# A change to a kernel

A Trainium2 kernel in raw Bass. Each change is traced through the code before it is run; then its result is given, and at the end why.

## The inputs

From the reference program:

~~~python
D_MODEL = 1024
BATCH = 1
SEQ = 512
DEPTH = 2
HEAD_DIM = 64
GRID_W = 64
BLOCK = 128
NA_HEADS = 8
NA_ROW_K = 8
NA_COL_K = 16
SW_Q_HEADS = 8
SW_KV_HEADS = 2
SW_WINDOW = 128
DIFF_HEADS = 4
N_BRANCH = 3
BRANCH_W = 512
D_FF = 2816
ROPE_THETA = 10000.0
EPS = 1e-6
NEG = -1e30
A_W = NA_HEADS * HEAD_DIM
B_QW = SW_Q_HEADS * HEAD_DIM
B_KVW = SW_KV_HEADS * HEAD_DIM
C_QKW = 2 * DIFF_HEADS * HEAD_DIM
C_VW = DIFF_HEADS * 2 * HEAD_DIM
SPLIT_SIZES = (A_W, A_W, A_W, B_QW, B_KVW, B_KVW, C_QKW, C_QKW, C_VW, N_BRANCH * D_MODEL)
IN_COLS = sum(SPLIT_SIZES)
DEPTH_2 = 1
N_META = 16
NEG_INF = -1e30
SWA_WINDOW = 128
SWA_Q_HEADS = 8
SWA_KV_HEADS = 2
SWA_GROUP = SWA_Q_HEADS // SWA_KV_HEADS
FOX_HEADS = 8
LRU_WIDTH = D_MODEL // 2
LRU_BLOCKS = 8
LRU_BLOCK_DIM = LRU_WIDTH // LRU_BLOCKS
CONV_WIDTH = 4
LRU_C = 8.0
REL_BUCKETS = 32
REL_MAX_DIST = 128
D_FF_2 = ((-(-8 * D_MODEL // 3)) + 255) // 256 * 256
IN_COLS_2 = sum(SPLIT_SIZES_2)
_drawn_inputs = setup_inputs
def setup_inputs(seed=0):
    out = dict(first_inputs(seed))
    for name, value in second_inputs(seed + 1).items():
        if name != "x":
            out[name + "_2"] = value
    return out
def setup_inputs(seed=0):
    import zlib
    import numpy as np
    out = dict(_drawn_inputs(seed))
    spreads = {}
    factors = {'sw_sink': 8.0,
     'rel_bias_table_2': 3.363,
     'norm_mix_2': 4.657,
     'swa_sinks_2': 200.0,
     'conv_b_2': 3.486,
     'lru_b_r_2': 32.579,
     'lru_b_i_2': 8.0,
     'norm_ffn_2': 7.299}
    for name, (base, spread) in spreads.items():
        noise = np.random.default_rng([zlib.crc32(name.encode()), seed]).standard_normal(out[name].shape)
        drawn = base * np.exp(spread * noise) if base else spread * noise
        out[name] = __import__('jax').numpy.asarray(drawn.astype(out[name].dtype))
    for name, factor in factors.items():
        out[name] = (out[name] * factor).astype(out[name].dtype)
    return out
~~~

## The kernel

This version passes the check below. Parts that the changes do not touch are left out, as marked.

~~~python
import math
from contextlib import ExitStack
import numpy as np
import concourse.bass as bass
from concourse import mybir
F32 = mybir.dt.float32
F32R = mybir.dt.float32r
ALU = mybir.AluOpType
ACT = mybir.ActivationFunctionType
AX = mybir.AxisListType
MUL, ADD, SUB, MAX, MIN = ALU.mult, ALU.add, ALU.subtract, ALU.max, ALU.min
P = 128
# ... lines 13 to 15 left out
TW = 528
X0 = 16
NEG = -1e30
LOWEST = -3.0e38
# ... lines 20 to 34 left out
def consts():
    f = np.float32
    c = {}
    c["ident"] = np.eye(P, dtype=f)
    c["ones"] = np.ones((P, P), f)
    pos = np.arange(512, dtype=f)
    inv = (f(10000.0) ** (-np.arange(0, 64, 2, dtype=f) / f(64))).astype(f)
    ang = (pos[:, None] * inv[None, :]).astype(f)
# ... lines 43 to 53 stand in the diff
    c["mask_t"] = np.where(k1 <= q, 0.0, NEG).astype(f)
    return c
# ... lines 56 to 61 left out
PAIRED = np.concatenate([np.arange(64) + 64 * h for t in range(4) for h in (t, t + 4)])
def pack(x):
# ... lines 64 to 92 left out
    def cols(v):
        return v.reshape(-1, P).T
    for l in range(2):
        for name, src in (("f1pre", "ffn1_pre_g"), ("f1post", "ffn1_post_g"), ("mpre", "mix_pre_g"),
                          ("mpost", "mix_post_g"), ("f2pre", "ffn2_pre_g"), ("f2post", "ffn2_post_g"),
                          ("subg", "diff_subln_g")):
# ... lines 99 to 103 left out
    put("final", 2, cols(x["norm_final_2"]))
    put("sink", 2, np.broadcast_to(x["swa_sinks_2"][0], (P, 8)))
    par[0:8, PCOLS["foxb", 2]] = x["fox_forget_bias_2"][0]
    put("convw", 2, cols(x["conv_w_2"][0].reshape(-1)))
    put("convb", 2, cols(x["conv_b_2"][0]))
    put("br", 2, cols(x["lru_b_r_2"][0]))
    put("bi", 2, cols(x["lru_b_i_2"][0]))
    put("lam", 2, cols(x["lru_lambda_2"][0]))
    out["par"] = par
# ... lines 113 to 121 stand in the diff
            o = 64 * (b % 2)
            lw[i, b // 2, o:o + 64, o:o + 64] = x[name][0][b]
    out["lruw"] = np.ascontiguousarray(lw.transpose(2, 0, 1, 3)).reshape(P, 1024)
    d = np.arange(P)
    scaled = np.log(np.maximum(d, 1).astype(f) / f(16)) / f(math.log(128 / 16))
    bucket = np.where(d < 16, d, np.minimum(16 + (scaled * 16).astype(np.int32), 31))
    dist = d[:, None] + P - np.arange(2 * P)[None, :]
    out["sbias"] = np.full((8, P, 2 * P), NEG, f)
# ... lines 130 to 136 left out
class Signal:
    def __init__(self, handle):
        self.handle, self.n, self.at = handle, 0, {}
    def up(self, *events):
        self.n += 1
        for event in events:
            self.at[event] = self.n
        return self.handle, 1
    def land(self, event):
        self.n += 16
        self.at[event] = self.n
        return self.handle, 16
# ... lines 149 to 151 left out
    def wait_ge(self, signal, *event):
        if self.counted is None:
            return
        value = self.counted[signal][event]
        if self.passed.get(signal, 0) < value:
            self.passed[signal] = value
            self.e.wait_ge(signal.handle, value)
# ... lines 159 to 168 left out
        self.kind = tag[0]
        self.last = first + len(pieces) - 1
class Fill:
    def __init__(self, jobs, quota):
        self.jobs, self.quota = jobs, quota
        self.ends, self.now = [], []
        cum, done = 0, 0
# ... lines 176 to 188 left out
def layer_of(v):
    return {0: 0, 1: 0, 2: 0, 3: 1, 4: 1, 5: 1, 6: 2, 7: 2}[v]
PRE = [("f1pre", 0), ("mpre", 0), ("f2pre", 0), ("f1pre", 1), ("mpre", 1), ("f2pre", 1), ("mpre", 2), ("fpre", 2)]
POST = [("f1post", 0), ("mpost", 0), ("f2post", 0), ("f1post", 1), ("mpost", 1), ("f2post", 1)]
def plan():
# ... lines 194 to 200 left out
    for v in range(8):
# ... lines 202 to 217 left out
        base = 23 if blk2 else 22
# ... lines 219 to 224 left out
        def values(st, idx):
# ... lines 226 to 307 left out
class Units:
    def __init__(self, name, units, lag, per_pair):
        self.name, self.units, self.lag, self.per_pair = name, units, lag, per_pair
        self.n = len(units)
        self.wait = 5 if name == "B" else 2
# ... lines 313 to 329 stand in the diff
        at = [16512]
        where = {}
        def area(name, size):
            where[name] = at[0]
            at[0] += size
        def sb(name, shape, dt, offset):
            return nc.alloc_sbuf_tensor_at(name, list(shape), dt, offset=offset)
        for name, size in (("h", 8 * TW * 4), ("uh", 8 * TW * 4), ("ul", 8 * TW * 4), ("raw", 3 * 4096),
# ... lines 338 to 345 left out
        raw = sb("raw", [P, 3, 1024], F32, where["raw"])
        wh = sb("wh", [P, 4, 1024], F32R, where["split"])
        wl = sb("wl", [P, 4, 1024], F32R, where["split"] + 4 * 4096)
        tmp = sb("tmp", [P, 6, TW], F32, where["tmp"])
# ... lines 350 to 353 left out
        ident = sb("ident", [P, P], F32, where["ident"])
        ones = sb("ones", [P, P], F32, where["ones"])
        maskt = sb("maskt", [P, P], F32, where["maskt"])
        X = where["X"]
        gh = sb("gh", [P, FT, TW], F32R, X)
        gl = sb("gl", [P, FT, TW], F32R, X + FT * TW * 4)
        stk = sb("stk", [P, 12, TW], F32R, X)
        y_x = sb("y_x", [P, 8, TW], F32, X)
        lru = sb("lru", [P, 20, 532], F32, X)
        XV = X + 12 * TW * 4
        V = sb("V", [P, 5, 512], F32, XV)
        PT = sb("PT", [P, 5, 512], F32, XV + 10240)
        XG = XV + 20480
        gates = sb("gates", [P, 2, TW], F32, XG)
        macc = sb("macc", [P, 8, TW], F32, XG + 2 * TW * 4)
# ... lines 369 to 372 left out
        gate_v = sb("gate_v", [P, TW], F32, XV - 4 * X0)
        gate_p = sb("gate_p", [P, TW], F32, XV + 10240 - 4 * X0)
# ... lines 375 to 381 stand in the diff
        sbias = sb("sbias", [P, 2, 256], F32, XT)
        cumb = sb("cumb", [P, 2, TW], F32, XT)
        ci = sb("ci", [P, 5, 8], F32, XT + 4224)
        cumt = sb("cumt", [8, TW], F32, XT + 4384)
        assert NPAR * 4 + 256 <= 1280 and XT + 7168 + 256 <= X + 44 * TW * 4 <= nc.sbuf_usable_end
        PS = ctx.enter_context(nc.psum_tensor("PS", [P, 4096], F32))
        def bank(b, c0=0, c1=512):
            return PS[:, 512 * b + c0:512 * b + c1]
        HB = NPAR
# ... lines 391 to 395 left out
        def sm(k, i):
            c = 64 + (k % 8) * 16 + i
            return small[:, c:c + 1]
        GB = [gates[:, 0, :], gates[:, 1, :], gate_v[:, :], gate_p[:, :]] + [stkf[:, i, :] for i in range(8, 12)]
        def gate_buf(v, n, m):
# ... lines 401 to 407 stand in the diff
            return [s, s + 3], [(s + 1, s + 2), (s + 4, s + 5)]
        def slots_of(st, p):
# ... lines 410 to 420 left out
        def values_banks(v, st):
            return {1: 5, 2: 6, 3: 7, 4: 3} if st == "C" else {j: 3 + i for i, j in enumerate(tiles(v))}
# ... lines 423 to 428 stand in the diff
            which, v, st, p = tag
            if st == "C" and p == 1:
                return 1 if which == "q" else 0
            if st == "C":
                return 3 if which == "q" else 4
            if st == "B":
                return 2 if (which, p) == ("q", 0) else 4
            if (st, p) == ("F", 1):
                return 2 if which == "q" else 3
# ... lines 438 to 456 left out
        def half(c):
# ... lines 458 to 471 left out
        class S:
            mm = Signal(ctx.enter_context(nc.semaphore("s_dense")))
            sc = Signal(ctx.enter_context(nc.semaphore("s_scores")))
            tp = Signal(ctx.enter_context(nc.semaphore("s_transposed")))
            pv = Signal(ctx.enter_context(nc.semaphore("s_values")))
            st = Signal(ctx.enter_context(nc.semaphore("s_sums")))
            hi = Signal(ctx.enter_context(nc.semaphore("s_weights_hi")))
            aa = Signal(ctx.enter_context(nc.semaphore("s_act_dense")))
            ex = Signal(ctx.enter_context(nc.semaphore("s_exp")))
            pt = Signal(ctx.enter_context(nc.semaphore("s_probabilities_t")))
            an = Signal(ctx.enter_context(nc.semaphore("s_act_norm")))
            lo = Signal(ctx.enter_context(nc.semaphore("s_weights_lo")))
            dv = Signal(ctx.enter_context(nc.semaphore("s_dve_dense")))
            sx = Signal(ctx.enter_context(nc.semaphore("s_softmax")))
            dn = Signal(ctx.enter_context(nc.semaphore("s_dve_norm")))
            pl = Signal(ctx.enter_context(nc.semaphore("s_pool")))
            raw = [Signal(ctx.enter_context(nc.semaphore(f"s_raw{i}"))) for i in range(3)]
            x = [Signal(ctx.enter_context(nc.semaphore(f"s_x{i}"))) for i in range(8)]
            o = [Signal(ctx.enter_context(nc.semaphore(f"s_o{i}"))) for i in range(8)]
            tab = [Signal(ctx.enter_context(nc.semaphore(f"s_tab{i}"))) for i in range(4)]
            tb = [Signal(ctx.enter_context(nc.semaphore(f"s_tb{i}"))) for i in range(2)]
            par = Signal(ctx.enter_context(nc.semaphore("s_par")))
            id = Signal(ctx.enter_context(nc.semaphore("s_id")))
            on = Signal(ctx.enter_context(nc.semaphore("s_on")))
# ... lines 496 to 505 stand in the diff
            if job.kind in ("dn", "out"):
                return S.dn, "wr", job.tag[1], job.tag[2], c
            return S.dv, "ev", job.tag, c
        def stack_guard(v, st, which, p):
# ... lines 510 to 518 left out
        def tensor_program(E):
# ... lines 520 to 524 left out
            def mm(out, lhs, rhs, start, stop):
                return e.matmul(out, lhs, rhs, start=start, stop=stop, skip_group_check=True)
# ... lines 527 to 694 left out
            def values(v, st):
# ... lines 696 to 714 left out
            def values_turned(v, st):
                b = 6
                take(b, S.aa, "vv", v, st, 1)
                E.wait_ge(S.dv, "ev", ("t", v, st), len(JOBS["t", v, st].chunks) - 1)
                E.wait_ge(S.id, "id")
                for j in range(1, 5):
                    i = e.transpose(bank(b, P * (j - 1), P * j), tmp[:, 3, tokens(j)], ident[:, :])
                i.then_inc(*S.tp.up(("vv", v, st, 1)))
                if v == 6:
                    take(7, S.aa, "vv", v, st, 0)
                    i = e.transpose(bank(7, 0, P)[0:16, :], tmp[:, 3, 0:16], ident[:, :])
# ... lines 726 to 731 stand in the diff
                else:
                    segs, off = [(k0, k1)], 512 * b - k0
                for a, z in segs:
                    o = PS[:, off + a:off + z]
                    mm(o, stk[:, q, tokens(j)], stk[:, ka, a:z], True, False)
                    i = mm(o, stk[:, q, tokens(j)], stk[:, kb, a:z], False, True)
                i.then_inc(*done.up(*events))
            def attention(v, st, fill):
# ... lines 740 to 750 left out
                for n in range(A.n + A.lag + 4):
                    if n < A.n:
                        x, j, kts = A.units[n]
                        p, hh = pair_of(st, x)
                        E.wait_ge(S.dv, "stk", ("q", v, st, p))
                        E.wait_ge(S.kd[0 if st in "BS" else p % 2], "halves", ("k", v, st, 0 if st in "BS" else p))
                        qs, ks = slots_of(st, p)
# ... lines 758 to 786 left out
                            i = mm(bank(b, q, q + 1), oblf[:, x, X0 + P * q:X0 + P * q + P], ones[:, 0:1], True, True)
                        i.then_inc(*S.st.up(("c_sum", v, x)))
# ... lines 789 to 795 stand in the diff
                take(b, S.pt, "pt", v, st, u)
                if 0 in kts:
# ... lines 798 to 809 stand in the diff
                x, j, kts = A.units[u]
                vc = v_cols(st, x)
                for t in (tiles(v) if st in "CAF" else tiles(v)[-4:][:1] + tiles(v)[:-4]):
                    E.wait_ge(S.aa, "vv", v, st, t)
# ... lines 814 to 817 left out
                if j == 1:
                    if st == "C":
                        take(b, S.an, "c_out", v, x)
# ... lines 821 to 826 stand in the diff
            def merge(v, n, m):
                tag = ("g", v, n, m)
# ... lines 829 to 831 left out
            def mixer(v):
                begin(v, [JOBS["q", v, "C", 0], JOBS["k", v, "C", 0], JOBS["g", v, 2, 0]], JOBS["q", v, "C", 1],
                      JOBS["k", v, "C", 1])
                values(v, "C")
# ... lines 836 to 905 left out
        def scalar_program(E):
            e, cut = E.e, [0]
            def act(out, in_, f, scale=1.0, **more):
                return e.activation(out, in_, f, scale=scale, **more)
# ... lines 910 to 917 left out
            def square(kind, v, m, src, scale=1.0, c=None):
                cols = norm_cols(kind, v) if c is None else half(c)
# ... lines 920 to 923 left out
            def prepare(v, m, c=None):
                cols = cols_of(v) if c is None else half_operand(v, c)
# ... lines 926 to 1020 left out
            def out(v):
                last = 0 if v < 6 else 2
                cols = slice(X0, TW)
# ... lines 1024 to 1045 left out
            def tanh(v, n, m):
                job = JOBS["g", v, n, m]
                l = layer_of(v)
                bias = 0.0 if v >= 6 else par[:, HB + 24 * l + 8 * n + m:HB + 24 * l + 8 * n + m + 1]
                if v < 6:
                    E.wait_ge(S.dn, "hb", l)
                for c, (c0, cn) in enumerate(job.chunks):
                    g = gate_buf(v, n, m)[:, c0:c0 + cn]
                    E.wait_ge(S.dv, "ev", job.tag, c)
                    act(g, g, ACT.Tanh, scale=0.5, bias=bias).then_inc(*S.aa.up(("tanh", v, n, m, c)))
            def stack(tag):
                which, v, st, p = tag
                src, cols = tmp[:, temp_of(tag), :], cols_of(v) if which == "k" else slice(X0, TW)
                for c in range(len(JOBS[tag].chunks)):
                    E.wait_ge(S.dv, "ev", tag, c)
                if st in "CB":
                    E.wait_ge(S.rp[turn_of(tag) == 2], "roped", tag)
                E.wait_ge(*stack_guard(v, st, which, p))
# ... lines 1064 to 1070 stand in the diff
                    E.wait_ge(*before)
                E.wait_ge(S.dn, "rt", "pre", v)
                vb = values_banks(v, st)
                for j in tiles(v):
                    r = slice(0, 16 if j == 0 else P)
                    E.wait_ge(S.mm, "vv", v, st, j)
                    if j == 0:
                        E.wait_ge(S.dv, "zero")
                    act(V[r, j, :], bank(vb[j])[r], ACT.Copy, scale=small[r, 8 + j:9 + j]).then_inc(
                        *S.aa.up(("vv", v, st, j)))
            def values_turned(v, st, before):
                if before is not None:
                    E.wait_ge(*before)
                E.wait_ge(S.tp, "vv", v, st, 1)
                act(V[:, 1:5, 0:P], bank(6).rearrange("p (j d) -> p j d", d=P), ACT.Copy).then_inc(
                    *S.aa.up(("vv", v, st, 1)))
                if v == 6:
                    E.wait_ge(S.tp, "vv", v, st, 0)
                    E.wait_ge(S.dv, "zero")
                    act(V[0:16, 0, 0:P], bank(7, 0, P)[0:16], ACT.Copy).then_inc(*S.aa.up(("vv", v, st, 0)))
            def exponential(v, st, n):
                x, j, kts = ATT[st].units[n]
                if st == "C":
                    for s in range(2):
                        k = 2 * n + s
                        b = (2, 4, 5)[k % 3]
                        dst = tmp[:, n % 3, X0:TW] if s == 0 else GB[n % 4][:, X0:TW]
# ... lines 1098 to 1102 left out
                        total = small[:, 192 + n:193 + n] if s == 0 else sm(k, 2)
                        act(dst, bank(b), ACT.Exp, bias=sm(k, 1), accum_out=total).then_inc(
# ... lines 1105 to 1111 stand in the diff
                    sink = pcol("sink", layer_of(v), head_of(x))
                    act(sm(n, 4), sink, ACT.Exp, bias=sm(n, 1)).then_inc(*S.ex.up(("es", v, st, n)))
            def scaled(v, st, n):
# ... lines 1115 to 1121 stand in the diff
                A = ATT[st]
                x, j, kts = A.units[u]
                if u >= len(A.units) // (4 if st == "C" else 8):
                    E.wait_ge(S.pv, st, v, u - len(A.units) // (4 if st == "C" else 8))
                big = [i for i in kts if i > 0]
                b = 6 + u % 2
                if 0 in kts:
                    b0, c0 = (b, 384) if st == "S" else (2, 0)
                    E.wait_ge(S.tp, "pt" if st == "S" else "pt0", v, st, u)
                    E.wait_ge(S.dv, "zero")
# ... lines 1132 to 1139 stand in the diff
                A = ATT[st]
                x, j, kts = A.units[u]
                if st == "C":
                    if j == 4:
                        E.wait_ge(S.pv, st, v, u)
                        act(obf[:, x, X0:TW], bank(3), ACT.Copy)
# ... lines 1146 to 1148 left out
                if j == 4:
                    b = 3 if st == "F" else (3, 2)[x % 2]
                    E.wait_ge(S.pv, st, v, u)
                    if st == "F":
                        E.wait_ge(S.mm, "job", ("br", v, 0, 7), 0)
                    act(obh[rows, t, X0:TW], bank(b)[rows, :], ACT.Copy).then_inc(*S.an.up(("oh", v, st, x)))
# ... lines 1155 to 1234 left out
            def mixer_2(v):
# ... lines 1236 to 1269 left out
                for m in range(4):
                    for a, (name, row) in enumerate((("br", 8), ("bi", 12))):
                        for c, (c0, cn) in enumerate(C2):
                            E.wait_ge(S.st, "lg", m, a, c)
                            act(lru[:, row + m, c0:c0 + cn], bank(4 + c, 0, cn), ACT.Sigmoid,
                                bias=pcol(name, 2, m)).then_inc(*S.aa.up(("lg", m, a, c)))
# ... lines 1276 to 1329 left out
        def vector_program(E):
# ... lines 1331 to 1338 left out
            def gather(kind, v, m, c=None):
                if m == 0:
                    return
                cols = norm_cols(kind, v) if c is None else half(c)
# ... lines 1343 to 1350 left out
                events = [("gathered", kind, v, m, *mine)]
# ... lines 1352 to 1357 left out
            def low(v, m, c=None):
                cols = cols_of(v) if c is None else half_operand(v, c)
# ... lines 1360 to 1370 left out
            def boundary(v):
# ... lines 1372 to 1377 left out
                for c in range(2):
                    cols = half(c)
# ... lines 1380 to 1441 left out
                def up(job):
                    f = job.tag[2]
                    for c, (c0, cn) in enumerate(job.chunks):
                        E.wait_ge(S.mm, "job", job.tag, c)
                        E.wait_ge(S.pl, "z", v, f, c)
                        tt(tmp[:, 2 + f % 2, c0:c0 + cn], bank(job.banks[c], 0, cn), tmp[:, f % 2, c0:c0 + cn], MUL).then_inc(
                            *S.dv.up(("ev", job.tag, c)))
# ... lines 1449 to 1484 left out
            def lambdas():
                E.wait_ge(S.lv, "lv")
                lv = cumb[:, 0, 0:512].rearrange("p (l a k d) -> p l a k d", l=2, a=2, k=2)
# ... lines 1488 to 1492 left out
                e.tensor_reduce(small[:, 0:4].rearrange("p (l a) -> p l a", l=2), pr, AX.X, ADD).then_inc(*S.dn.up(("lv",)))
# ... lines 1494 to 1556 left out
            def tables(v):
# ... lines 1558 to 1560 left out
                E.wait_ge(S.tab[1], "sin", v)
                tt(sin[:, :], sin[:, :], rb[:, 0, X0:TW], MUL).then_inc(*S.dv.up(("tables", v)))
            def rope(job, v):
                tag, which = job.tag, job.kind
# ... lines 1565 to 1567 left out
                for dst, table in ((temp_of(tag), cos), (turn, sin)):
                    if dst == turn and turn in turned:
                        E.wait_ge(S.rp[turn == 2], "roped", turned[turn])
                    if which == "q":
                        i = stt(tmp[:, dst, xs], ps, 0.125, table[:, :], MUL, MUL)
                    else:
                        i = tt(tmp[:, dst, xs], ps, table[:, :], MUL)
                i.then_inc(*S.dv.up(("ev", tag, 0)))
                turned[turn] = tag
            def stack(tag):
                which, v, st, p = tag
                src, cols = tmp[:, temp_of(tag), :], cols_of(v) if which == "k" else slice(X0, TW)
                E.wait_ge(S.aa, "cp", tag)
# ... lines 1581 to 1587 stand in the diff
                i.then_inc(*S.dv.up(("stk", tag)))
                marks[tag] = cut[0]
            def maximum(v, st, n):
                x, j, kts = ATT[st].units[n]
                if st == "C":
                    for s in range(2):
                        k = 2 * n + s
                        E.wait_ge(S.sc, st, v, n, s)
                        e.tensor_reduce(sm(k, 1), bank((2, 4, 5)[k % 3]), AX.X, MAX, negate=True).then_inc(
                            *S.sx.up(("max", v, st, n, s)))
                    return
                k0, k1 = span_of(st, kts)
                if k0 == 0 and k1 == TW:
# ... lines 1601 to 1607 stand in the diff
                if st == "F":
                    E.wait_ge(S.aa, "ci")
                    E.wait_ge(S.tb[x % 2], "cum", x)
                    stt(ee, ps, ci[:, j, x:x + 1], cumb[:, x % 2, 0:k1], ADD, SUB).then_inc(*S.sx.up(("max", v, st, n)))
                    E.wait_ge(S.mt, "mt")
                    E.wait_ge(S.sx, "max", v, st, n)
                    dg = tmp[:, n % 4, k1 - P:k1]
                    tt(dg, dg, maskt[:, :], ADD).then_inc(*S.sx.up(("masked", v, st, n)))
                    E.wait_ge(S.sx, "masked", v, st, n)
                    e.tensor_reduce(sm(n, 1), ee, AX.X, MAX, negate=True).then_inc(*S.sx.up(("ng", v, st, n)))
# ... lines 1618 to 1626 stand in the diff
                    bias, floor = maskb[:, off:off + k1 - k0], pcol("sink", l, head_of(x))
                else:
                    E.wait_ge(S.tb[x % 2], "bias", x)
                    off = 256 - (k1 - k0)
                    bias, floor = sbias[:, x % 2, off:off + k1 - k0], pcol("sink", l, head_of(x))
                e.tensor_tensor_reduce(ee, ps, bias, 1.0, floor, ADD, MAX, sm(n, 0)).then_inc(*S.sx.up(("max", v, st, n)))
                E.wait_ge(S.sx, "max", v, st, n)
                ts(sm(n, 1), sm(n, 0), -1.0, None, MUL).then_inc(*S.sx.up(("ng", v, st, n)))
# ... lines 1635 to 1641 stand in the diff
                    tt(l, l, sm(n, 4), ADD).then_inc(*S.sx.up(("sum", v, st, n)))
                    E.wait_ge(S.sx, "sum", v, st, n)
# ... lines 1644 to 1647 left out
                ts(ee, ee, d, None, MUL).then_inc(*S.sx.up(("p", v, st, n)))
            def divide(v, n):
                k, c = 2 * n + 1, NLAM + layer_of(v)
                E.wait_ge(S.ex, "exp", v, "C", n, 1)
                e.reciprocal(sm(k, 3), sm(k, 2)).then_inc(*S.sx.up(("d", v, "C", n)))
                E.wait_ge(S.dn, "lambda")
                E.wait_ge(S.sx, "d", v, "C", n)
                ts(sm(k, 3), sm(k, 3), small[:, 192 + n:193 + n], par[:, c:c + 1], MUL, MUL).then_inc(
                    *S.sx.up(("lam", v, "C", n)))
            def combine(v, n):
                e0, e1 = tmp[:, n % 3, X0:TW], GB[n % 4][:, X0:TW]
                E.wait_ge(S.sx, "lam", v, "C", n)
                stt(e0, e1, sm(2 * n + 1, 3), e0, MUL, ADD).then_inc(*S.sx.up(("p", v, "C", n)))
# ... lines 1661 to 1715 left out
            def mixer(v):
                rstd(v)
                q, k = ("q", v, "C", 0), ("k", v, "C", 0)
                q1, k1 = ("q", v, "C", 1), ("k", v, "C", 1)
# ... lines 1720 to 1811 left out
                e.tensor_tensor_scan(cumt[:, :], ones_, z, 0.0, MUL, ADD).then_inc(*S.dv.up(("cum",)))
# ... lines 1813 to 1978 left out
        def gpsimd_program(E):
            e = E.e
            tt = e.tensor_tensor
            def ffn(v):
                for f in range(FT):
                    for c, (c0, cn) in enumerate(JOBS["gate", v, f].chunks):
                        z = tmp[:, f % 2, c0:c0 + cn]
                        E.wait_ge(S.aa, "silu", v, f, c)
                        tt(z, z, rb[:, 0, c0:c0 + cn], MUL).then_inc(*S.pl.up(("z", v, f, c)))
            def rotate(tag):
                E.wait_ge(S.dv, "ev", tag, 0)
                for a, o in ((32, 0), (0, 32), (96, 64), (64, 96)):
                    e.dma_start(tmp[o:o + 32, temp_of(tag), X0:TW], tmp[a:a + 32, turn_of(tag), X0:TW], accum_op=ADD).then_inc(
                        *S.rp[turn_of(tag) == 2].land(("roped", tag)))
            def merge(v, n, m, first):
                for c, (c0, cn) in enumerate(JOBS["br", v, n, m].chunks):
                    g = gate_buf(v, n, m)[:, c0:c0 + cn]
                    E.wait_ge(S.dv, "ev", ("br", v, first, m), c)
                    E.wait_ge(S.dv, "ev", ("br", v, n, m), c)
                    if n == (2 if v == 6 else 0):
# ... lines 1999 to 2018 stand in the diff
                rotate(("q", v, "C", 1))
                rotate(("k", v, "C", 1))
# ... lines 2021 to 2026 left out
                    if job.kind in "qk":
                        rotate(job.tag)
# ... lines 2029 to 2036 stand in the diff
                    merge(v, 0, m, 2)
            def bias(x):
# ... lines 2039 to 2042 left out
                e.dma_start(sbias[:, x % 2, :], T["sbias"][x]).then_inc(*S.tb[x % 2].land(("bias", x)))
            def sums(x):
# ... lines 2045 to 2048 left out
                E.wait_ge(S.rv, "cum")
                src = bass.AP(CUM.tensor, x * TW, [[0, P], [1, TW]])
                e.dma_start(cumb[:, x % 2, :], src).then_inc(*S.tb[x % 2].land(("cum", x)))
            def mixer_2(v):
# ... lines 2053 to 2055 left out
                E.wait_ge(S.dv, "cum")
                e.dma_start(CUM, cumt[:, :]).then_inc(*S.rv.land(("cum",)))
# ... lines 2058 to 2076 left out
        def sync_program(E):
            e, loaded = E.e, [0]
            def pieces(end):
                while loaded[0] < min(end, len(PIECES)):
                    p = loaded[0]
                    name, idx, k0, kn = PIECES[p]
                    src = T[name][idx]
                    if width(p) == 1024 and name in ("wv", "wv2"):
                        src = src.rearrange("p k n -> p (k n)")
                    else:
                        src = src[:, k0:k0 + kn, :].rearrange("p k n -> p (k n)")
# ... lines 2088 to 2091 left out
            def halves(tag):
                which, v, st, p = tag
                pieces(loaded_at(marks, tag))
                E.wait_ge(S.dv, "stk", tag)
                cols = cols_of(v)
                for hh in range(2):
                    own, other = slice(64 * hh, 64 * hh + 64), slice(64 - 64 * hh, 128 - 64 * hh)
                    for s in slots_of(st, p)[1][hh]:
                        e.dma_start(stk[other, s, cols].bitcast(F32), stk[own, s, cols].bitcast(F32)).then_inc(*S.kd[p % 2].land(("halves", tag)))
            e.dma_start(par[:, 0:NPAR], T["par"]).then_inc(*S.par.land(("par",)))
            e.dma_start(ident[:, :], T["c_ident"]).then_inc(*S.id.land(("id",)))
            e.dma_start(ones[:, :], T["c_ones"]).then_inc(*S.on.land(("on",)))
            for m in range(KT):
                e.dma_start(h[:, m, X0:TW], T["xt"][m]).then_inc(*S.x[m].land(("x", m)))
                if m in (0, 2, 4):
                    pieces(loaded[0] + 1)
            e.dma_start(cumb[:, 0, 0:512], T["lamv"]).then_inc(*S.lv.land(("lv",)))
            e.dma_start(maskt[:, :], T["c_mask_t"]).then_inc(*S.mt.land(("mt",)))
            for v in (1, 4):
                pieces(JOBS["q", v, "C", 0].first + 5)
                E.wait_ge(S.mm, "job", ("dn", v - 1, 7), 1)
                e.dma_start(cos[:, :], T["c_cos"]).then_inc(*S.tab[0].land(("cos", v)))
                e.dma_start(sin[:, :], T["c_sin"]).then_inc(*S.tab[1].land(("sin", v)))
                e.dma_start(maskb[:, :], T["c_mask_b"]).then_inc(*S.tab[2].land(("mask", v)))
                for p in range(4):
                    halves(("k", v, "C", p))
# ... lines 2118 to 2124 stand in the diff
                for p in range(4):
                    halves(("k", v, "A", p))
# ... lines 2127 to 2132 left out
            E.wait_ge(S.pv, "F", 6, 31)
            e.dma_start(lru[:, 18:20, 0:512], T["lruw"].rearrange("p (a n) -> p a n", a=2)).then_inc(*S.tab[3].land(("lw",)))
            pieces(len(PIECES))
            for m in range(KT):
                E.wait_ge(S.dn, "out", m)
                e.dma_start(OUT[m], tmp[:, m % 6, X0:TW]).then_inc(*S.o[m].land(("o", m)))
# ... lines 2139 to 2161 left out
            sync_program(Seat(e, counted))
def program(nc, arrays):
# ... lines 2164 to 2170 stand in the diff
    from concourse.bass_utils import run_bass_kernel_spmd as _run
    arrays = pack({k: _np.asarray(v) for k, v in inputs.items()})
# ... lines 2173 to 2176 left out
    return _np.ascontiguousarray(o.reshape(D, 512).T).reshape(1, 512, D)
~~~

## The check

Each version is built for the chip and then run in the instruction-level simulator with its race detector on. The run must end, and the outputs must be finite and agree with the reference within bounds. A version can fail by a data race, a semaphore race, a deadlock, NaN or inf, wrong values, a read of memory that it has not written, or a refusal by the build. The simulator fills memory that was never written with NaN and refuses most reads of bytes that still belong to an earlier tile.

## Change 1, to the kernel above

~~~diff
--- before.py
+++ after.py
@@ -43,11 +43,6 @@
     cos, sin = np.cos(ang).astype(f).T, np.sin(ang).astype(f).T
     c["cos"] = np.concatenate([cos] * 4, 0)
     c["sin"] = np.concatenate([sin, -sin] * 2, 0)
-    col = np.arange(64)
-    start = np.clip(col - 8, 0, 48)
-    ok = (col[None, :] >= start[:, None]) & (col[None, :] < start[:, None] + 16)
-    m = np.where(ok, 0.0, NEG).astype(f)
-    c["mask_a"] = np.concatenate([m, m], 0)
     q, k = np.arange(P)[:, None], np.arange(3 * P)[None, :]
     c["mask_b"] = np.where(np.abs(q + P - k) <= 128, 0.0, NEG).astype(f)
     k1 = np.arange(P)[None, :]
@@ -113,9 +108,14 @@
     out["lamv"] = np.ascontiguousarray(np.broadcast_to(np.stack(
         [np.concatenate([x[f"diff_lambda_{a}"][l] for a in ("q1", "k1", "q2", "k2")]) for l in range(2)]
     ).reshape(1, 512), (P, 512)))
-    rp = np.zeros((2, 8, 15, 64, P), f)
-    rp[..., 48:79] = x["na_rpb"][:, :, :, None, :]
-    out["rpb"] = rp
+    out["rpb"] = np.full((2, 8, P, 768), NEG, f)
+    for t, (q0, k0) in enumerate(((0, 0), (16, 8), (48, 32))):
+        q, k = np.arange(P)[:, None], np.arange(2 * P)[None, :]
+        qc, kc = q0 + q % 16, k0 + k % 32
+        dr, dc = k // 32 - q // 16 + 7, kc - qc + 15
+        start = np.clip(qc - 8, 0, 48)
+        np.copyto(out["rpb"][..., 256 * t:256 * t + 256], x["na_rpb"][:, :, dr, np.clip(dc, 0, 30)],
+                  where=(kc >= start) & (kc < start + 16))
     lw = np.zeros((2, 4, P, P), f)
     for i, name in enumerate(("lru_w_r_2", "lru_w_i_2")):
         for b in range(8):
@@ -313,17 +313,19 @@
 ATT = {
     "C": Units("C", [(x, j, [1, 2, 3, 4]) for x in range(4) for j in range(1, 5)], 2, 4),
     "B": Units("B", [(x, j, [i for i in (j - 1, j, j + 1) if 1 <= i <= 4]) for x in range(8) for j in range(1, 5)], 3, 8),
-    "A": Units("A", [(x, j, [1, 2, 3, 4]) for x in range(8) for j in range(1, 5)], 3, 8),
+    "A": Units("A", [(x, j, [1, 2]) for x in range(8) for j in range(1, 5)], 3, 8),
     "S": Units("S", [(x, j, [j - 1, j]) for x in range(8) for j in range(1, 5)], 3, 8),
     "F": Units("F", [(x, j, list(range(j + 1))) for x in range(8) for j in range(1, 5)], 3, 8),
 }
 def span_of(st, kts):
     if st == "F":
         return 0, key_range(kts[-1])[1]
+    if st == "A":
+        return 0, 256
     return key_range(kts[0])[0], key_range(kts[-1])[1]
 def head_of(x):
     return x // 2 + 4 * (x % 2)
-def build(nc, T, OUT, CUM):
+def build(nc, T, OUT, CUM, VAL):
     JOBS, PIECES, FILLS = plan()
     ctx = ExitStack()
     with ctx:
@@ -375,7 +377,6 @@
         stkf = sb("stkf", [P, 12, TW], F32, X)
         XT = XG + 18 * TW * 4
         tb = sb("tb", [P, 2, 896], F32, XT)
-        maska = sb("maska", [P, 64], F32, XT + 7168)
         cos = sb("cos", [P, 512], F32, XT)
         sin = sb("sin", [P, 512], F32, XT + 2048)
         maskb = sb("maskb", [P, 384], F32, XT + 4096)
@@ -401,7 +402,7 @@
             if (v < 6 and n == 2) or (v == 6 and n == 0):
                 return macc[:, m, :]
             if v < 6:
-                return GB[m] if n == 1 else GB[m % 4]
+                return GB[m] if n == 1 else [GB[0], GB[1], tmp[:, 2, :], tmp[:, 3, :]][m % 4]
             return gates[:, m % 2, :]
         def pair_slots(p):
             s = 6 * (p % 2)
@@ -423,6 +424,19 @@
         def tokens(j):
             q0 = 0 if j == 0 else X0 + P * (j - 1)
             return slice(q0, q0 + P)
+        def grid(ap):
+            return ap.rearrange("p (r c) -> p r c", c=64)
+        def scores_of(st, n, k0, k1):
+            if st == "A":
+                return tmp[:, n % 4 // 2, 256 * (n % 2) + k0:256 * (n % 2) + k1]
+            return tmp[:, n % 3 if st == "C" else n % 4, k0:k1]
+        def by_window(ap):
+            return ap.rearrange("p (w r c) -> p w r c", r=8, c=16)
+        def window(j):
+            return [(0, 0, 0), (16, 8, 1), (32, 24, 1), (48, 32, 2)][j - 1]
+        def window_values(j, r):
+            i = 2 * j + r - 2
+            return V[:, i, :] if i < 5 else PT[:, i - 5, :]
         def cols_of(v):
             return slice(0, TW) if v == 6 else slice(X0, TW)
         def temp_of(tag):
@@ -496,10 +510,12 @@
             lv = Signal(ctx.enter_context(nc.semaphore("s_lv")))
             mt = Signal(ctx.enter_context(nc.semaphore("s_mt")))
             rv = Signal(ctx.enter_context(nc.semaphore("s_rv")))
+            vw = Signal(ctx.enter_context(nc.semaphore("s_values_out")))
+            vi = Signal(ctx.enter_context(nc.semaphore("s_windows")))
             rp = [Signal(ctx.enter_context(nc.semaphore(f"s_rope{i}"))) for i in range(2)]
             kd = [Signal(ctx.enter_context(nc.semaphore(f"s_k_halves{i}"))) for i in range(2)]
         signals = [S.mm, S.sc, S.tp, S.pv, S.st, S.hi, S.aa, S.ex, S.pt, S.an, S.lo, S.dv, S.sx, S.dn, S.pl, S.par,
-                   S.id, S.on, S.lv, S.mt, S.rv, *S.raw, *S.x, *S.o, *S.tab, *S.tb, *S.rp, *S.kd]
+                   S.id, S.on, S.lv, S.mt, S.rv, *S.raw, *S.x, *S.o, *S.tab, *S.tb, *S.rp, *S.kd, S.vw, S.vi]
         def freed(job, c):
             if job.kind == "dn" and job.tag[1] != 7 or job.kind == "out" and job.tag[1] != 6:
                 return S.aa, "y", job.tag[1], job.tag[2], c
@@ -726,6 +742,13 @@
                     i.then_inc(*S.tp.up(("vv", v, st, 0)))
             def scores(v, st, n, b, q, ka, kb, done, *events):
                 x, j, kts = ATT[st].units[n]
+                if st == "A":
+                    k0 = window(j)[1]
+                    w = stk[:, q, tokens(j)]
+                    mm(bank(b, 0, 256), w, grid(stk[:, ka, X0:TW])[:, :, k0:k0 + 32], True, False)
+                    i = mm(bank(b, 0, 256), w, grid(stk[:, kb, X0:TW])[:, :, k0:k0 + 32], False, True)
+                    i.then_inc(*done.up(*events))
+                    return
                 k0, k1 = span_of(st, kts)
                 if k0 == 0 and k1 == TW:
                     segs, off = [(0, X0), (X0, TW)], 512 * b + 496
@@ -789,7 +812,6 @@
             def turned(v, st, u):
                 A = ATT[st]
                 x, j, kts = A.units[u]
-                buf = u % 3 if st == "C" else u % 4
                 E.wait_ge(S.id, "id")
                 E.wait_ge(S.ex if st == "F" else S.sx, "p", v, st, u)
                 b = 6 + u % 2
@@ -798,12 +820,14 @@
                     b0, c0 = (6 + u % 2, 384) if st == "S" else (2, 0)
                     if st == "F":
                         take(2, S.pt, "pt0", v, st, u)
-                    i = e.transpose(bank(b0, c0, c0 + P)[0:16, :], tmp[:, buf, 0:16], ident[:, :])
+                    i = e.transpose(bank(b0, c0, c0 + P)[0:16, :], scores_of(st, u, 0, 16), ident[:, :])
                     i.then_inc(*S.tp.up(("pt0", v, st, u)))
                 for a in kts:
                     if a > 0:
                         k0, k1 = key_range(a)
-                        i = e.transpose(bank(b, P * (a - 1), P * a), tmp[:, buf, k0:k1], ident[:, :])
+                        if st == "A":
+                            k0, k1 = P * (a - 1), P * a
+                        i = e.transpose(bank(b, P * (a - 1), P * a), scores_of(st, u, k0, k1), ident[:, :])
                 i.then_inc(*S.tp.up(("pt", v, st, u)))
             def weighted(v, st, u):
                 A = ATT[st]
@@ -821,6 +845,14 @@
                     else:
                         take(b, S.dv, "ol", v, st, x)
                 c = slice(P * (j - 1), P * j)
+                if st == "A":
+                    E.wait_ge(S.vi, "windows", v)
+                    q = window(j)[0]
+                    out = grid(bank(b))[:, :, q:q + 16]
+                    for r in range(2):
+                        i = mm(out, window_values(j, r)[:, vc], PT[:, 3 + r, c], r == 0, r == 1)
+                    i.then_inc(*S.pv.up((st, v, u)))
+                    return
                 for a in kts:
                     i = mm(bank(b, c.start, c.stop), V[:, a, vc], PT[:, a, c], a == kts[0], a == kts[-1])
                 i.then_inc(*S.pv.up((st, v, u)))
@@ -1064,7 +1096,10 @@
                 qs, ks = slots_of(st, p)
                 for hh in range(2):
                     own = slice(64 * hh, 64 * hh + 64)
-                    i = act(stk[own, qs[hh] if which == "q" else ks[hh][0], cols], src[own, cols], ACT.Copy)
+                    dst, part = stk[own, qs[hh] if which == "q" else ks[hh][0], cols], src[own, cols]
+                    if (st, which) == ("A", "q"):
+                        dst, part = by_window(dst), grid(part).rearrange("p r (w c) -> p w r c", c=16)
+                    i = act(dst, part, ACT.Copy)
                 i.then_inc(*S.aa.up(("cp", tag)))
             def values(v, st, before):
                 if before is not None:
@@ -1105,7 +1140,7 @@
                             *S.ex.up(("exp", v, st, n, s)))
                     return
                 k0, k1 = span_of(st, kts)
-                ee = tmp[:, n % 4, k0:k1]
+                ee = scores_of(st, n, k0, k1)
                 E.wait_ge(S.sx, "ng", v, st, n)
                 act(ee, ee, ACT.Exp, bias=sm(n, 1), accum_out=sm(n, 2)).then_inc(*S.ex.up(("exp", v, st, n)))
                 if st in "BS":
@@ -1115,7 +1150,7 @@
                 x, j, kts = ATT[st].units[n]
                 if st == "F":
                     k0, k1 = span_of(st, kts)
-                    ee = tmp[:, n % 4, k0:k1]
+                    ee = scores_of(st, n, k0, k1)
                     E.wait_ge(S.sx, "d", v, st, n)
                     act(ee, ee, ACT.Copy, scale=sm(n, 3)).then_inc(*S.ex.up(("p", v, st, n)))
             def turned(v, st, u):
@@ -1132,8 +1167,9 @@
                     act(PT[0:16, 0, P * (j - 1):P * j], bank(b0, c0, c0 + P)[0:16, :], ACT.Copy).then_inc(
                         *S.pt.up(("pt0", v, st, u)))
                 a, z = big[0], big[-1] + 1
+                to = 2 if st == "A" else 0
                 E.wait_ge(S.tp, "pt", v, st, u)
-                act(PT[:, a:z, P * (j - 1):P * j],
+                act(PT[:, a + to:z + to, P * (j - 1):P * j],
                     bank(b, P * (a - 1), P * (z - 1)).rearrange("p (i q) -> p i q", q=P), ACT.Copy).then_inc(
                     *S.pt.up(("pt", v, st, u)))
             def outputs(v, st, u):
@@ -1581,7 +1617,10 @@
                 qs, ks = slots_of(st, p)
                 for hh in range(2):
                     own, other = slice(64 * hh, 64 * hh + 64), slice(64 - 64 * hh, 128 - 64 * hh)
-                    if which == "q":
+                    if (st, which) == ("A", "q"):
+                        part = grid(src[own, cols]).rearrange("p r (w c) -> p w r c", c=16)
+                        i = tt(by_window(stk[other, qs[hh], cols]), part, by_window(stk[own, qs[hh], cols]), SUB)
+                    elif which == "q":
                         i = tt(stk[other, qs[hh], cols], src[own, cols], stk[own, qs[hh], cols], SUB)
                     else:
                         i = tt(stk[own, ks[hh][1], cols], src[own, cols], stk[own, ks[hh][0], cols], SUB)
@@ -1601,7 +1640,7 @@
                     ps = PS[:, 2048 + 496:2048 + 496 + TW]
                 else:
                     ps = bank(4 + n % 2, 0, k1 - k0)
-                ee = tmp[:, n % 4, k0:k1]
+                ee = scores_of(st, n, k0, k1)
                 E.wait_ge(S.sc, st, v, n)
                 if n >= 4:
                     E.wait_ge(S.tp, "pt", v, st, n - 4)
@@ -1618,9 +1657,9 @@
                     return
                 l = layer_of(v)
                 if st == "A":
-                    E.wait_ge(S.pl, "tb", v, x)
-                    off = (6 - 2 * (j - 1)) * 64
-                    bias, floor = tb[:, x % 2, off:off + 512], LOWEST
+                    E.wait_ge(S.tb[x % 2], "table", v, x)
+                    off = 256 * window(j)[2]
+                    bias, floor = tb[:, x % 2, off:off + 256], LOWEST
                 elif st == "B":
                     E.wait_ge(S.tab[2], "mask", v)
                     off = P if j == 1 else 0
@@ -1635,7 +1674,7 @@
             def normalise(v, st, n):
                 x, j, kts = ATT[st].units[n]
                 k0, k1 = span_of(st, kts)
-                ee, l, d = tmp[:, n % 4, k0:k1], sm(n, 2), sm(n, 3)
+                ee, l, d = scores_of(st, n, k0, k1), sm(n, 2), sm(n, 3)
                 E.wait_ge(S.ex, "exp", v, st, n)
                 if st in "BS":
                     E.wait_ge(S.ex, "es", v, st, n)
@@ -1999,20 +2038,20 @@
                         E.wait_ge(S.pl, "macc", v, 1, m, c)
                     tt(macc[:, m, c0:c0 + cn], macc[:, m, c0:c0 + cn], g, ADD).then_inc(*S.pl.up(("macc", v, n, m, c)))
             def table(v, x):
-                if x > 7:
-                    return
-                th = T["rpb"].tensor
-                base = (layer_of(v) * 8 + x) * 15 * 64 * P + 63
-                dst = tb[:, x % 2, :].rearrange("p (r c) -> p r c", c=64)
                 if x > 1:
                     E.wait_ge(S.sx, "max", v, "A", 4 * (x - 2) + 3)
-                e.dma_start(dst[0:64], bass.AP(th, base + 64 * P, [[127, 64], [64 * P, 14], [1, 64]])).then_inc(
-                    *S.tb[x % 2].land(("half", v, x)))
-                e.dma_start(dst[64:128], bass.AP(th, base, [[127, 64], [64 * P, 14], [1, 64]])).then_inc(
-                    *S.tb[x % 2].land(("table", v, x)))
-                E.wait_ge(S.tab[3], "mask", v)
-                E.wait_ge(S.tb[x % 2], "table", v, x)
-                tt(dst, dst, maska[:, :].unsqueeze(1).to_broadcast([P, 14, 64]), ADD).then_inc(*S.pl.up(("tb", v, x)))
+                e.dma_start(tb[:, x % 2, 0:768], T["rpb"][layer_of(v), x]).then_inc(*S.tb[x % 2].land(("table", v, x)))
+            def values_out(v):
+                for j in range(1, 5):
+                    E.wait_ge(S.aa, "vv", v, "A", j)
+                    e.dma_start(VAL[P * (j - 1):P * j, :], V[:, j, :]).then_inc(*S.vw.land(("values", v)))
+            def windows_in(v):
+                E.wait_ge(S.vw, "values", v)
+                E.wait_ge(S.pl, "macc", v, 1, 3, 0)
+                for j in range(1, 5):
+                    for r in range(2):
+                        src = bass.AP(VAL.tensor, (256 * r + window(j)[1]) * 512, [[64 * 512, 4], [512, 32], [1, 512]])
+                        e.dma_start(window_values(j, r), src).then_inc(*S.vi.land(("windows", v)))
             def mixer(v):
                 rotate(("q", v, "C", 0))
                 rotate(("k", v, "C", 0))
@@ -2029,8 +2068,11 @@
                 E.wait_ge(S.sx, "max", v, "B", 31)
                 for x in range(2):
                     table(v, x)
+                values_out(v)
                 for m in range(KT):
                     merge(v, 1, m, 2)
+                    if m == 3:
+                        windows_in(v)
                 for x in range(2, 8):
                     table(v, x)
                 for m in range(KT):
@@ -2118,7 +2160,6 @@
                 halves(("k", v, "B", 0))
                 pieces(JOBS["q", v, "A", 0].first + 6)
                 E.wait_ge(S.sx, "max", v, "B", 31)
-                e.dma_start(maska[:, :], T["c_mask_a"]).then_inc(*S.tab[3].land(("mask", v)))
                 if v == 4:
                     for m in range(KT):
                         e.dma_start(h[:, m, 0:X0], T["metat"][m]).then_inc(*S.x[m].land(("meta", m)))
@@ -2164,7 +2205,8 @@
     T = {k: nc.dram_tensor(f"in_{k}", list(v.shape), F32, kind="ExternalInput").ap() for k, v in arrays.items()}
     out = nc.dram_tensor("out_t", [KT, P, 512], F32, kind="ExternalOutput").ap()
     cum = nc.dram_tensor("cum_d", [8, TW], F32, kind="Internal").ap()
-    build(nc, T, out, cum)
+    val = nc.dram_tensor("val_d", [512, 512], F32, kind="Internal").ap()
+    build(nc, T, out, cum, val)
 def kernel(**inputs):
     import numpy as _np
     import concourse.bacc as _bacc
~~~

### Trace

1. Hunks in order.
   - `consts`: drops `mask_a`.
   - `pack`: `rpb` becomes [2, 8, 128, 768], three 256-column tables with the mask folded in.
   - `ATT["A"]`: `[1, 2]`, span 0..256; `build` gains `VAL`.
   - `maska` goes. `gate_buf` for n=0 uses tmp 2 and 3 where it used `gate_v` and `gate_p`.
   - Helpers `grid`, `scores_of`, `by_window`, `window`, `window_values`.
   - Semaphores `vw`, `vi`.
   - Tensor: windowed `scores`, `turned`, `weighted`.
   - Scalar: `stack` permutes q; `turned` writes PT slots 3 and 4.
   - Vector: `stack`, `maximum`, `normalise`.
   - GpSimd: simpler `table`, new `values_out` and `windows_in`. Sync loses the mask load. `program` adds `val_d`.

2. Window geometry. `window(j)` gives (q0, k0): (0,0), (16,8), (32,24), (48,32), each with 32 key columns. With start = clip(q-8, 0, 48): queries 0..15 need columns 0..22; 16..31 need 8..38; 32..47 need 24..54; 48..63 need 40..63. All are covered. Windows 2 and 3 are unclipped and have the same offsets, so sharing table 1 is right.

3. Bias values. `dr = k // 32 - q // 16 + 7` runs 0..14 and `dc = kc - qc + 15` stays in 0..30 under the mask. The old table put column `dc` at 48+dc, read at 63+kc-qc: the same index. Advanced indexing gives (2,8,128,256), equal to the destination slice, and the `where` of (128,256) broadcasts. Excluded entries are finite `NEG`.

4. Query order. `by_window` puts query (w, r, c) at 128w+16r+c, and `part` is reordered to w, r, c with steps 16, 64, 1. `tokens(j)` then takes exactly window j-1. The vector subtraction uses the same order for source and high half. Is a three-free-dim pattern legal for it? The Trainium skill's page on DVE operands gives tensor_tensor three 3-D patterns, and its SBUF page counts the partition separately as active channels. Three free dims fit. Both inputs start at `own`, one quadrant.

5. Scores. The moving operand is 8 rows × 32 columns, 256 elements, into `bank(b, 0, 256)`, within one bank. `maximum` reads `bank(4 + n % 2, 0, 256)` and 256 bias columns at 0, 256 or 512, under the 768 loaded. The matmul pairs a 2-D output with a 3-D moving operand of equal count; the per-partition streams agree. How strictly the builder compares shapes is not printed.

6. Score slots. Unit n goes to tmp row n%4//2, half n%2: 0 → row 0 [0,256), 1 → row 0 [256,512), 2 and 3 → row 1, 4 → row 0 again. Reuse is held by `E.wait_ge(S.tp, "pt", v, st, n - 4)`. For n<4, do B's last units still have rows 0 and 1? Their transposes precede A's scores on the tensor queue; matmuls complete in order, and `S.sc` is awaited before the write. That closes it.

7. Table loads. x=0 and 1 load after `max` B 31; x=2 waits for A unit 3, x=7 for unit 23, each the last unit of x-2. The consumer waits `"table", v, x`. Both waits on the removed mask (`S.tab[3]` and `S.pl "tb"`) left with it; the `lw` use of `tab[3]` stands alone.

8. Value round trip. `values_out` waits `vv` for j=1..4, then four DMAs land on `vw`: 64 in total for v=1, 128 after v=4. `windows_in` waits the full count, so neither the DRAM read nor the overwrite of V can precede the stores. Source offset `(256 * r + window(j)[1]) * 512` starts at grid row 4r, column k0, and takes 4 × 32 tokens. The largest is row 256+32+3*64+31 = 511, in bounds. The source counts [4, 32, 512] meet a [128, 512] destination: equal element counts and order. The destination steps partitions only in dim 0; whether the builder accepts unequal ranks is not printed.

9. Destination of the windows. i = 2j+r-2 is 0..7: V 0..4, then PT 0..2. Who else uses these bytes? `gate_v[:, 16:]` is V slot 0 and `gate_p[:, 16:]` is PT slot 0. Gates n=1 use them at m=2 and 3. `windows_in` runs after merge m=3 and waits `"macc", v, 1, 3, 0`, so both merges have completed if that job has one chunk; q's single event 0 suggests 512-column chunks here, though the job list is left out. Gates n=0 would overwrite windows during A, but now use tmp 2 and 3, which A's scores leave free. B's reads of PT 1 and 2 precede the A values through `before`, whose value is left out.

10. tmp 2 and 3 as gates. B used them for scores. The n=0 gate jobs for m=0 and 1 need buffers freed by the n=1 merges, hence after B; if those for m=2 and 3 come behind them, vector's evacuation follows a later tensor job, so B's transposes are complete. Could A's q/k temporaries be there? The closing lines of `temp_of` are left out, but the old A scores already occupied all of rows 0..3, so temporaries live during A had to lie elsewhere. Later scratch users after the last merge are not printed.

11. Transposed probabilities. A's two transposes fill bank columns 0..255, and scalar copies them to PT 3 and 4 (`a + to` = 3, `z + to` = 5). Windows occupy PT 0..2, so nothing overlaps. From u=4 the write waits for `pv` of u-4, the same j column.

12. Weighted sum. PT 3+r holds grid rows 4r..4r+3 × 32 columns, the order of `window_values(j, r)`. The output is `grid(bank(b))[:, :, q:q + 16]`, 8×16, in (r, c) order, which restores token order. By the PSUM page, `start` clears bits for the whole bank, not data; r=0 and r=1 run consecutively, and the next j uses other columns. Correct sums.

13. Cycle? Tensor's first A `weighted` waits `vi`, which waits merge (1,3), which needs `br` (1,0..3). If those jobs came later on the tensor queue, this would hang. The plan and loop are left out. Evidence: the old GpSimd order already put all eight n=1 merges before `table(v, 2)`, needed at unit 8; and n=1 gates 4..7 sit in stkf 8..11, which pair 1 takes. So those jobs come early, but before `weighted` 0 exactly is unseen. `values_out` ahead of the merges needs only A's values, from B's end.

14. VAL across layers: v=1 reads finish before tensor's `vi` wait, far ahead of v=4's `vv`. Ordered.

15. Weighing: no fault follows from the printed lines. The leftover risks are a hang from job placement, then a builder shape check. The riskiest new access is the window DMA into V 0 and PT 0, closed by `E.wait_ge(S.pl, "macc", v, 1, 3, 0)` together with the tmp move of the n=0 gates. The forecast is a pass.

Verdict before the run: it passes the check (chance of passing: 71 in 100).

### Result

The version passed the check. It also gave the right result on a Trainium2 chip.

## Why change 1 passed

A near version failed with a data race:

~~~text
RaceCondition: Single-core race (core 0)
WRITE(V_69) without proper synchronization with prior op READ(gate_v_77) which is Pool instruction #88, but this WRITE is only synchronized with Pool instructions through #27. The current op is SDMA packets on SWDGE queue 0 (qPoolDynamic) engines 0,1,2,3 (#58 on engine 0).
Prior Instruction I-29688 :  PL TensorTensor wait:S[s_dve_dense]>=148 out=[dt.float32@macc_72_set+1072:[[4224, 128], [1, 512]]] in=[dt.float32@macc_72_set+1072:[[4224, 128], [1, 512]], dt.float32@gate_v_77_set+16:[[528, 128], [1, 512]]] op=AluOpType.add  update:S[s_pool]++1
[cut]
~~~

From that version to this one (the hunks that bear on the fault; 7 others are left out):

~~~diff
--- before.py
+++ after.py
@@ -403,5 +403,5 @@
                 return macc[:, m, :]
             if v < 6:
-                return GB[m] if n == 1 else GB[m % 4]
+                return GB[m] if n == 1 else [GB[0], GB[1], tmp[:, 2, :], tmp[:, 3, :]][m % 4]
             return gates[:, m % 2, :]
         def pair_slots(p):
@@ -427,4 +427,8 @@
         def grid(ap):
             return ap.rearrange("p (r c) -> p r c", c=64)
+        def scores_of(st, n, k0, k1):
+            if st == "A":
+                return tmp[:, n % 4 // 2, 256 * (n % 2) + k0:256 * (n % 2) + k1]
+            return tmp[:, n % 3 if st == "C" else n % 4, k0:k1]
         def by_window(ap):
             return ap.rearrange("p (w r c) -> p w r c", r=8, c=16)
@@ -2045,4 +2048,5 @@
             def windows_in(v):
                 E.wait_ge(S.vw, "values", v)
+                E.wait_ge(S.pl, "macc", v, 1, 3, 0)
                 for j in range(1, 5):
                     for r in range(2):
~~~

The riskiest new access is the window load into `V[:, 0]` and `PT[:, 0]`. Those bytes also carry `gate_v[:, X0:]` and `gate_p[:, X0:]`, which the n=1 merges for m=2 and m=3 read on Pool.

`windows_in` is traced on Pool after the m=3 merge, but by the message program order alone does not order the DMA behind the adds: the write was "only synchronized with Pool instructions through #27" while the read is Pool #88. The add names `macc_72_set+1072`, and 1072 = 2·528 + 16, so m=2; from the trace order on Pool it is likely the n=1 merge, and the write likely the load of window (1, 0), i = 0.

The line that closes it is `E.wait_ge(S.pl, "macc", v, 1, 3, 0)`. The code counts `S.pl` upward by one per Pool add, so the m=3 value includes the m=2 add. The `vw` wait covers only the stores.

The n=0 gates could have written into loaded windows (the place of their jobs is left out); the new `gate_buf` list sends them to tmp rows 2 and 3, which `scores_of` frees by packing A's scores into rows 0 and 1. The near run stopped earlier, so that second hazard is not run.

The trace in hindsight. Step 9 decided it: it named the shared bytes, the n=1 gates at m=2 and 3, and the wait that the near version lacks. Its condition "if that job has one chunk" is likely met: the printed add, for m=2, has operands that run 512 columns from offset 16.

Step 9 on `before`, step 10 on `temp_of` and later tmp users, and step 13 on job placement rested on left-out lines. The pass settles for this build that tensor's `vi` wait does not hang, that the DMA's [4, 32, 512] source and the 2-D matmul output were accepted, and that the checker saw no race over tmp 2 and 3. The chip's right result is separate evidence.

To carry over. When a DMA issued from Pool starts to reuse bytes that earlier Pool compute reads under another name, check for a wait on that compute's completion count, and check that later writers of the old name have moved elsewhere.
